# A change to a kernel

A Trainium2 kernel in raw Bass. Each change is traced through the code before it is run; then its result is given, and at the end why.

## The inputs

From the reference program:

~~~python
D_MODEL = 1024
BATCH = 1
SEQ = 512
DEPTH = 1
DEC_BATCH = 1
DEC_SEQ = 2048
PAST_LEN = 128
N_Q_HEADS = 8
N_KV_HEADS = 2
HEAD_DIM = 64
WINDOW = 128
ATTN_BLOCK = 128
GLA_HEADS = 4
GLA_HEAD_K = 64
GLA_HEAD_V = 128
GLA_GATE_RANK = 16
GLA_GATE_NORMALIZER = 16.0
GLA_CHUNK = 16
N_EXPERTS = 16
EXPERT_HIDDEN = 1024
CAPACITY_FACTOR = 2
NORM_EPS = 1e-6
ATTN_Q_WIDTH = N_Q_HEADS * HEAD_DIM
ATTN_KV_WIDTH = N_KV_HEADS * HEAD_DIM
GLA_KEY_WIDTH = GLA_HEADS * GLA_HEAD_K
GLA_VAL_WIDTH = GLA_HEADS * GLA_HEAD_V
IN_SPLITS = (ATTN_Q_WIDTH, ATTN_KV_WIDTH, ATTN_KV_WIDTH, GLA_KEY_WIDTH, GLA_KEY_WIDTH,
             GLA_VAL_WIDTH, GLA_VAL_WIDTH, GLA_GATE_RANK, GLA_GATE_RANK, D_MODEL, D_MODEL)
IN_WIDTH = (ATTN_Q_WIDTH + 2 * ATTN_KV_WIDTH + 2 * GLA_KEY_WIDTH + 2 * GLA_VAL_WIDTH
            + 2 * GLA_GATE_RANK + 2 * D_MODEL)
kernel_name = 'hybrid_swa_gla_ec_encoder'
~~~

The reference program's inputs, by name, type and shape:

~~~text
x_prompt: float32 [1, 512, 1024]
x_sample: float32 [1, 2048, 1024]
c_prompt: float32 [1, 1024]
c_sample: float32 [1, 1024]
w_ada: float32 [1, 1024, 6144]
b_ada: float32 [1, 6144]
norm_pre_mix: float32 [1, 1024]
norm_post_mix: float32 [1, 1024]
w_in: float32 [1, 1024, 4384]
attn_sink: float32 [1, 8]
gla_wa2_fwd: float32 [1, 16, 256]
gla_ba_fwd: float32 [1, 256]
gla_wa2_bwd: float32 [1, 16, 256]
gla_ba_bwd: float32 [1, 256]
gla_norm: float32 [1, 128]
w_branch_attn: float32 [1, 512, 1024]
w_branch_gla: float32 [1, 512, 1024]
w_out: float32 [1, 1024, 1024]
norm_pre_ffn: float32 [1, 1024]
norm_post_ffn: float32 [1, 1024]
w_router: float32 [1, 1024, 16]
w_gate_e: float32 [1, 16, 1024, 1024]
w_up_e: float32 [1, 16, 1024, 1024]
w_down_e: float32 [1, 16, 1024, 1024]
~~~

## The kernel

This version passes the check below. Parts that the changes do not touch are left out, as marked.

~~~python
from contextlib import ExitStack
import concourse.bass as bass
from concourse import mybir
from concourse.alu_op_type import AluOpType as ALU
ACT = mybir.ActivationFunctionType
AX = mybir.AxisListType.X
F32 = mybir.dt.float32
F32R = mybir.dt.float32r
BF16 = mybir.dt.bfloat16
I32 = mybir.dt.int32
U32 = mybir.dt.uint32
P = 128
D = 1024
KD = D // P
N_PROMPT, N_SAMPLE = 512, 2048
T = N_PROMPT + N_SAMPLE
BLK = 512
NB = T // BLK
TPB = BLK // P
# ... lines 20 to 27 left out
N_EXP, HID = 16, 1024
CAP_P, CAP_S = 2 * N_PROMPT // N_EXP, 2 * N_SAMPLE // N_EXP
CAP = CAP_P + CAP_S
WCH = 2048
# ... lines 32 to 37 left out
def wait(eng, sem, value):
    if isinstance(value, int) and value <= 0:
        return
    eng.wait_ge(sem, value)
# ... lines 42 to 47 left out
class Mem:
# ... lines 49 to 54 left out
    def sb(self, name, shape, dt=F32):
        return self.stack.enter_context(self.nc.sbuf_tensor(f"{self.name}_{name}", shape, dt))
    def ps(self, name, shape, dt=F32):
        return self.stack.enter_context(self.nc.psum_tensor(f"{self.name}_{name}", shape, dt))
    def sem(self, name):
        self.sems.append(self.held.enter_context(self.nc.semaphore(f"{self.name}_{name}")))
        return self.sems[-1]
def clear_spent(pool, K):
    if K.spent is not None:
        for sem in K.spent.sems:
# ... lines 65 to 68 left out
    K.spent = M
# ... lines 70 to 74 left out
    K.ident = K.sb("ident", [P, P])
    K.a1 = K.sb("a1", [P, NB, KD])
    K.b1 = K.sb("b1", [P, NB, KD])
    K.a2 = K.sb("a2", [P, 2, KD])
    K.b2 = K.sb("b2", [P, 2, KD])
    K.cS = K.sb("cS", [P, KD, 2])
    K.neghalf = K.sb("neghalf", [P, 32])
    K.carried = K.sem("wait_carried")
    K.spent = None
    K.w_raw = K.sb("w_raw", [P, 2, WCH])
    K.h_raw = K.sb("h_raw", [P, 3, 2, BLK])
    K.h0_stored = K.sem("h0_stored")
    K.pa_w, K.gla_w = [K.sem(f"pa_w{i}") for i in range(2)], [K.sem(f"gla_w{i}") for i in range(2)]
    K.gla_h = [K.sem(f"gla_h{i}") for i in range(3)]
    K.mix_w, K.mix_a = [K.sem(f"mix_w{i}") for i in range(2)], [K.sem(f"mix_a{i}") for i in range(2)]
def load_pa_w(sp, I, K, m):
    wv = I["w_in"][0].rearrange("(k p) n -> p k n", p=P)
    name, sem = CHUNKS[m % len(CHUNKS)], K.pa_w[m % 2]
# ... lines 93 to 127 left out
def load_mix_a(sp, K, S, b, i):
    o = S["oa" if i < 2 else "og"]
    src = o[2 * (i % 2):2 * (i % 2) + 2, :, b * BLK:(b + 1) * BLK].rearrange("c p n -> p c n")
    sp.dma_start(K.h_raw[:, i % 2], src).then_inc(K.mix_a[i % 2], 16)
def routing_memory(nc, K):
    K.gate1 = K.sb("gate1", [P, 2, D])
    K.logit = K.sb("logit", [P, NT, N_EXP])
    K.place = K.sb("place", [P, CAP_S], BF16)
    K.pos = K.sb("pos", [P, NT, N_EXP])
    K.vals = K.sb("vals", [P, NT, N_EXP, 5], BF16)
def phase_front(nc, K, I, S):
    CW, NCH = 256, 2 * D // 256
    with Mem(nc, "front") as M:
# ... lines 141 to 146 left out
        eye, pick = M.sb("eye", [P, 2, 4]), M.sb("pick", [P, 2])
# ... lines 148 to 155 left out
        bank = [pt[0], pt[1], pt[2], pa[0], pa[1], pa[2], pa[3], pt[0]]
        s_c, s_small, s_x = M.sem("c_loaded"), M.sem("small_loaded"), M.sem("x_loaded")
# ... lines 158 to 160 left out
        s_sq, s_ms, s_rstd, s_xn = M.sem("squares"), M.sem("mean_square"), M.sem("rstd"), M.sem("x_normed")
        s_t, s_ha, s_hd = M.sem("transposed"), M.sem("h_even"), M.sem("h_odd")
        with nc.Block() as block:
            @block.sync
            def _(sp):
# ... lines 166 to 175 left out
                for i in range(4):
                    sp.wait_ge(s_ha, i + 1)
                    sp.wait_ge(s_hd, i + 1)
                    src = K.h_raw[:, i] if i < 3 else h67[:]
# ... lines 180 to 323 left out
def phase_proj_attn(nc, K, I, S):
# ... lines 325 to 333 left out
    with Mem(nc, "pa") as M:
        h_raw = K.h_raw
# ... lines 336 to 366 left out
        s_c, s_z = M.sem("consts_loaded"), M.sem("wa2_zeroed")
# ... lines 368 to 383 left out
        s_x, s_hst = [M.sem(f"x_loaded{i}") for i in range(2)], [K.sem(f"h_stored{i}") for i in range(2)]
        s_sq, s_ms, s_rstd, s_xn = M.sem("squares"), M.sem("mean_square"), M.sem("rstd"), M.sem("x_normed")
# ... lines 386 to 409 left out
        with nc.Block() as block:
            @block.sync
            def _(sp):
# ... lines 413 to 415 left out
                def load_x(i):
                    wait(sp, s_hst[i % 2], 16 * (i // 2))
                    sp.dma_start(x[:, i % 2], x_rows(i)).then_inc(s_x[i % 2], 16)
# ... lines 419 to 598 left out
            def _(dve):
# ... lines 600 to 663 left out
                def norm_x(i):
                    dve.wait_ge(s_rstd, i + 1)
                    dve.tensor_scalar(x[:, i % 2], x[:, i % 2], rstd[:, 0:1], None, ALU.mult).then_inc(s_xn, 1)
# ... lines 667 to 939 left out
def phase_gla(nc, K, I, S):
# ... lines 941 to 948 left out
    WB, RING, SG = 3, 3, 4
    with Mem(nc, "gla") as M:
# ... lines 951 to 956 left out
        X = M.sb("X", [P, 2, 2, NLEV + 2, 2, P])
# ... lines 958 to 971 left out
        h_raw = K.h_raw
# ... lines 973 to 975 left out
        sg = M.sb("sg", [P, SG, BLK])
# ... lines 977 to 985 left out
        s_c, s_m, s_z = M.sem("consts_loaded"), M.sem("mask_step"), M.sem("zeroed")
# ... lines 987 to 1034 left out
        def split_h_hi(act, b, ks):
            for j in ks:
# ... lines 1037 to 1042 left out
                act.copy(h_hi[:, j], h_raw[:, i % RING, j % 2]).then_inc(d_hhi, 1)
        def split_h_lo(dve, b):
            for j in range(KD):
                i = 4 * b + j // 2
                dve.wait_ge(d_hhi, b * KD + j + 1)
                dve.tensor_tensor(h_lo[:, j], h_raw[:, i % RING, j % 2], h_hi[:, j].bitcast(F32), ALU.subtract).then_inc(d_hlo, 1)
        def ends_block(n):
            return n % 16 == 15 and n < N_U - 1
        with nc.Block() as block:
# ... lines 1052 to 1065 left out
            def _(sp):
# ... lines 1067 to 1110 left out
                with nc.allow_non_contiguous_dma(reason="a small vector onto partitions"):
                    sp.dma_start(gnorm[:], I["gla_norm"].rearrange("b p -> p b")).then_inc(s_c, 16)
# ... lines 1113 to 1119 left out
                for n in range(NBW):
# ... lines 1121 to 1126 left out
                    if n == 4:
                        for i in range(2):
                            sp.wait_ge(K.ada_stored[i], 512)
                        with nc.allow_non_contiguous_dma(reason="small vectors onto partitions"):
                            for g in range(2):
                                sp.dma_start(col[:, g].rearrange("p j k -> p (j k)"),
                                             S["ada"][g:g + 1, D:3 * D].rearrange("b (k p) -> p (b k)", p=P)).then_inc(s_col, 16)
                            sp.dma_start(bias2[:].rearrange("p j k -> p (j k)"),
                                         I["b_ada"][:, 3 * D:5 * D].rearrange("b (k p) -> p (b k)", p=P)).then_inc(s_col, 16)
# ... lines 1136 to 1168 left out
            def _(dve):
                def b_sums(n):
# ... lines 1171 to 1173 left out
                    dve.tensor_tensor_scan(B[:, u, 2:4].rearrange("p c n -> p (c n)"),
                                           keep[:, 2:4].rearrange("p c n -> p (c n)"),
                                           L[:, u, 2:4].rearrange("p c n -> p (c n)"), 0.0, ALU.mult, ALU.add).then_inc(b_B, 1)
# ... lines 1177 to 1205 left out
                def sums(t):
# ... lines 1207 to 1213 left out
                    dve.tensor_tensor_scan(B[:, u].rearrange("p c n -> p (c n)"), keep[:].rearrange("p c n -> p (c n)"),
                                           L[:, u].rearrange("p c n -> p (c n)"), 0.0, ALU.mult, ALU.add).then_inc(f_B, 1)
# ... lines 1216 to 1237 left out
                def norm(t):
# ... lines 1239 to 1241 left out
                    dve.tensor_tensor(on[:, u].rearrange("p (c f) n -> p f c n", f=2), p_o,
                                      rstd[:, u].unsqueeze(3).broadcast_to([P, 2, 2, HV]), ALU.mult).then_inc(f_on, 1)
# ... lines 1244 to 1251 left out
                def modulation():
                    dve.wait_ge(s_col, 64)
                    dve.tensor_tensor(col[:], col[:], bias2[:].unsqueeze(1).broadcast_to([P, 2, 2, KD]), ALU.add).then_inc(s_biased, 1)
# ... lines 1255 to 1303 left out
                dve.wait_ge(s_c, 16)
# ... lines 1305 to 1337 left out
            def _(act):
                def read_unit(n):
# ... lines 1340 to 1343 left out
                    act.copy(sg[:, n % SG], pd[n % 2][:]).then_inc(d_ev, 1)
# ... lines 1345 to 1417 left out
            def _(pool):
                def store_gate(n):
                    pool.wait_ge(d_ev, n + 1)
                    b, i = n // 16, n % 16
                    pool.dma_start(S["gate"][i][:, b * BLK:(b + 1) * BLK], sg[:, n % SG]).then_inc(d_st[n % SG], 16)
# ... lines 1423 to 1427 left out
                def times_k(t):
# ... lines 1429 to 1432 left out
                    pool.tensor_tensor(xk, xk, k[:, u].rearrange("p c n -> p (c n)").unsqueeze(1)
                                       .broadcast_to([P, KF + 1, 2 * P]), ALU.mult).then_inc(f_x, 1)
                def rms(t):
# ... lines 1436 to 1439 left out
                    pool.tensor_scalar(r, s2, 1.0 / HV, EPS, ALU.mult, ALU.add).then_inc(f_ms, 1)
# ... lines 1441 to 1589 left out
def phase_mix(nc, K, I, S):
    NM, NUB = 12, 24
    BANKS, RAW, WB = 5, 3, 3
    LAST = NB - 1
    with Mem(nc, "mix") as M:
        a_raw = K.h_raw
        a_hi, a_lo = M.sb("a_hi", [P, 8, BLK], F32R), M.sb("a_lo", [P, 8, BLK], F32R)
        w_third = M.sb("w_third", [P, WCH])
        w_raw = [K.w_raw[:, 0], K.w_raw[:, 1], w_third[:]]
        w_hi, w_lo = M.sb("w_hi", [P, WB, WCH], F32R), M.sb("w_lo", [P, WB, WCH], F32R)
        m_hi, m_lo = M.sb("m_hi", [P, KD, BLK], F32R), M.sb("m_lo", [P, KD, BLK], F32R)
        sg = M.sb("sg", [P, 2, 2, BLK])
        mix = M.sb("mix", [P, TPB, D])
# ... lines 1603 to 1617 stand in the diff
        s_half, s_u, s_ra, s_rd = M.sem("half_done"), M.sem("unit_done"), M.sem("unit_read_act"), M.sem("unit_read_dve")
        s_mg, s_mhi, s_mlo = M.sem("merged"), M.sem("merged_hi"), M.sem("merged_lo")
        s_q1, s_v1, s_r1 = M.sem("squares1"), M.sem("mean1"), M.sem("rstd1")
        s_x = [M.sem(f"x_loaded{i}") for i in range(2)]
        s_n, s_x1, s_q2, s_v2, s_r2 = M.sem("mix_normed"), M.sem("x1"), M.sem("squares2"), M.sem("mean2"), M.sem("rstd2")
        s_xn, s_t, s_te, s_l, s_le = M.sem("xn"), M.sem("turned"), M.sem("turned_read"), M.sem("logits"), M.sem("logits_kept")
        s_last = K.last_stored = K.sem("last_x1_stored")
        s_row, s_add, s_gate, s_g2 = M.sem("rows_spread"), M.sem("gate_biased"), M.sem("gate_made"), M.sem("gate2_stored")
        s_x1st, s_xnst = K.sem("x1_stored"), K.sem("xn_stored")
        K.x1_stored, K.xn_stored = s_x1st, s_xnst
        def width(m):
            return WCH if m % NM >= 8 else KD * P
        def group(b):
            return 0 if b == 0 else 1
# ... lines 1632 to 1636 left out
        def read(pe, u):
            v = u - BANKS
            if v < 0:
                return
            b, i = v // NUB, v % NUB
            if i < 16:
# ... lines 1643 to 1658 stand in the diff
                def load_w(g):
                    if g >= NB * NM:
                        return
                    wait(sp, s_wlo, g - RAW + 1)
                    load_mix_w(sp, I, g % NM, w_raw[g % RAW], s_w[g % RAW])
                def load_a(b, i):
                    wait(sp, s_alo, b * 4 + i - 1)
                    load_mix_a(sp, K, S, b, i)
                def load_gate(b, c):
                    g = b * KD + c
                    if g >= NB * KD:
                        return
                    wait(sp, s_mlo, g - 1)
# ... lines 1672 to 1685 stand in the diff
                load_a(0, 3)
                load_w(2)
                for i in range(4):
# ... lines 1689 to 1695 stand in the diff
                    for g in range(2):
                        sp.dma_start(gate[:, g], S["ada"][g:g + 1, 3 * n * D:(3 * n + 1) * D].broadcast_to([P, D])).then_inc(s_row, 16)
                    sp.dma_start(beside[:, 0], I["b_ada"][:, at:at + D].broadcast_to([P, D])).then_inc(s_row, 16)
                    sp.dma_start(beside[:, 1], I[("norm_post_mix", "norm_post_ffn")[n]].broadcast_to([P, D])).then_inc(s_row, 16)
                for b in range(NB):
                    for m in range(NM):
# ... lines 1702 to 1704 left out
                        if b == 0 and m == 8:
                            sp.wait_ge(s_gate, 4)
                            sp.dma_start(S["gate2"], mix[:, 0:2].rearrange("p g d -> p (g d)")).then_inc(s_g2, 16)
                        if b and m in (2, 4):
                            load_x(b - 1, (m + 2) // 2)
                        if 1 <= m < 7:
                            load_gate(b, m + 1)
                        if m >= 8 and b < LAST:
                            load_a(b + 1, m - 8)
                    load_gate(b + 1, 0)
# ... lines 1715 to 1724 stand in the diff
            def _(act):
                def split(g):
                    if g >= NB * NM:
# ... lines 1728 to 1730 left out
                    elif g >= WB:
# ... lines 1732 to 1740 left out
                def gate(g):
# ... lines 1742 to 1744 left out
                    act.activation(sg[:, g % 2], sg[:, g % 2], ACT.Sigmoid).then_inc(s_sg, 1)
                def evict(b, n, t):
                    u = b * NUB + 16 + 4 * n + t
                    act.wait_ge(s_u, u + 1)
                    if n == 0 and t == 0:
# ... lines 1750 to 1752 left out
                        wait(act, s_xn, b * TPB)
                        wait(act, s_t, b * TPB * 2)
                    act.copy(mix[:, t, n * 512:(n + 1) * 512], bank(u)[:]).then_inc(s_ra, 1)
# ... lines 1756 to 1766 stand in the diff
                def post_b(b, t):
                    for i in range(2):
                        act.wait_ge(s_t, (b * TPB + t) * 2 + i + 1)
                        if i == 0:
                            wait(act, s_l, b * TPB + t)
                        act.copy(xT[:, 4 * i:4 * i + 4], p_x[i][:]).then_inc(s_te, 1)
                def keep_hi(g):
# ... lines 1774 to 1776 left out
                    act.copy(m_hi[:, g % KD], sg[:, g % 2, 0]).then_inc(s_mhi, 1)
# ... lines 1778 to 1782 left out
                for b in range(NB):
                    for m in range(NM):
# ... lines 1785 to 1788 left out
                        if b and m in (1, 3, 5, 7):
                            post_a(b - 1, m // 2)
                        if b and m in (2, 4, 6, 8):
                            post_b(b - 1, m // 2 - 1)
                        if m < 7:
                            gate(g + 1)
                        if m >= 8 and b < LAST:
# ... lines 1796 to 1799 left out
                            for t in range(TPB):
                                evict(b, 0, t)
                        if m == 11:
# ... lines 1803 to 1811 stand in the diff
                    if g >= NB * NM:
                        return
                    dve.wait_ge(s_whi, g + 1)
# ... lines 1815 to 1817 left out
                def split_a(b, i):
                    dve.wait_ge(s_ahi, b * 4 + i + 1)
                    dve.tensor_tensor(a_lo[:, 2 * i:2 * i + 2], a_raw[:, i % 2], a_hi[:, 2 * i:2 * i + 2].bitcast(F32),
                                      ALU.subtract).then_inc(s_alo, 1)
                def merge(b, c):
                    g = b * KD + c
                    dve.wait_ge(s_sg, g + 1)
                    for j in range(2):
                        u = b * NUB + 2 * c + j
                        dve.wait_ge(s_u, u + 1)
                        dve.tensor_tensor(sg[:, g % 2, j], sg[:, g % 2, j], bank(u)[:], ALU.mult).then_inc(s_rd, 1)
                    dve.wait_ge(s_rd, 2 * g + 2)
                    dve.tensor_tensor(sg[:, g % 2, 0], sg[:, g % 2, 0], sg[:, g % 2, 1], ALU.add).then_inc(s_mg, 1)
                def keep_lo(g):
                    dve.wait_ge(s_mhi, g + 1)
                    dve.tensor_tensor(m_lo[:, g % KD], sg[:, g % 2, 0], m_hi[:, g % KD].bitcast(F32),
                                      ALU.subtract).then_inc(s_mlo, 1)
                def scale_mix(b, t):
                    n = b * TPB + t
                    dve.wait_ge(s_r1, n + 1)
                    if n == 0:
                        dve.wait_ge(s_gate, 4)
                    dve.scalar_tensor_tensor(out=mix[:, t], in0=mix[:, t], scalar=r1[:, t:t + 1],
# ... lines 1841 to 1856 stand in the diff
                split(1)
                for b in range(NB):
                    for m in range(NM):
                        if 1 <= m <= 8:
# ... lines 1861 to 1895 stand in the diff
                    pool.tensor_scalar(r, ss, 1.0 / D, EPS, ALU.mult, ALU.add).then_inc(s_v, 1)
                    pool.wait_ge(s_v, n)
                    pool.tensor_tensor(r, r, K.neghalf[:, 0:1], ALU.pow).then_inc(s_o, 1)
                def rms1(b, t):
                    n = b * TPB + t
                    pool.wait_ge(s_q1, n + 1)
                    wait(pool, s_n, n - TPB + 1)
                    rms(ss1[:, t:t + 1], r1[:, t:t + 1], s_v1, s_r1, n + 1)
                def rms2(b, t):
                    n = b * TPB + t
                    pool.wait_ge(s_q2, n + 1)
                    wait(pool, s_xn, n - TPB + 1)
                    wait(pool, s_le, n - TPB + 1)
                    rms(ss2[:, t:t + 1], r2[:, t:t + 1], s_v2, s_r2, n + 1)
# ... lines 1910 to 1916 stand in the diff
                    pool.wait_ge(s_row, 64 * (n + 1))
                    for g in range(2):
                        pool.tensor_tensor(gate[:, g], gate[:, g], beside[:, 0], ALU.add).then_inc(s_add, 1)
# ... lines 1920 to 1922 left out
                for b in range(LAST):
                    for t in range(TPB):
                        rms1(b, t)
                    for t in range(TPB):
                        n = b * TPB + t
                        add_x(pool, b, t)
                        pool.wait_ge(s_x1, n + 1)
                        pool.dma_start(S["x1"][n * P:(n + 1) * P, :], mix[:, t]).then_inc(s_x1st, 16)
# ... lines 1931 to 1942 stand in the diff
                def turn_x1(b, t):
                    n = b * TPB + t
                    pe.wait_ge(s_x1, n + 1)
                    for i in range(2):
                        wait(pe, s_te, 2 * n - 1 + i)
                        for k in range(4 * i, 4 * i + 4):
                            ins = pe.transpose(p_x[i][:, k % 4], mix[:, t, k * P:(k + 1) * P], K.ident[:])
                        ins.then_inc(s_t, 1)
# ... lines 1951 to 1964 stand in the diff
                    for j in range(2):
                        u = b * NUB + 2 * c + j
                        read(pe, u)
                        for k in range(4 * j, 4 * j + 4):
                            if c == 0:
                                pe.wait_ge(s_alo, b * 4 + k // 2 + 1)
# ... lines 1971 to 1991 left out
                for b in range(NB):
                    for m in range(NM):
                        pe.wait_ge(s_wlo, b * NM + m + 1)
                        if b and m in (2, 4, 6, 8):
# ... lines 1996 to 2010 stand in the diff
    PT = N_PROMPT // P
    STEPS = 15
    NZ = 4
    with Mem(nc, "route") as M:
# ... lines 2015 to 2029 left out
        zero = M.sb("zero", [P, NZ * D])
        p_c, p_3 = M.ps("p_c", [P, GE]), M.ps("p_3", [P, 2, 3, N_EXP])
        p_w, p_t = M.ps("p_w", [P, NT, N_EXP]), M.ps("p_t", [P, NT, N_EXP])
        s_v, s_g, s_e, s_o = M.sem("vector_step"), M.sem("consts"), M.sem("exp_done"), M.sem("order")
        s_x, s_z, s_zst = M.sem("shifted"), M.sem("zeroed"), M.sem("y_zeroed")
# ... lines 2035 to 2038 left out
        with nc.Block() as block:
# ... lines 2040 to 2047 left out
            def _(pool):
                pool.memset(ones[:], 1.0)
                pool.memset(tri[:], 1.0)
                pool.memset(cap[:, 0:N_EXP], float(CAP_P))
# ... lines 2052 to 2067 left out
            def _(act):
                act.wait_ge(s_x, 1)
# ... lines 2070 to 2094 left out
            def _(dve):
# ... lines 2096 to 2101 left out
                dve.tensor_tensor(aff[:], K.logit[:], mx[:].unsqueeze(2).broadcast_to([P, NT, N_EXP]),
                                  ALU.subtract).then_inc(s_x, 1)
# ... lines 2104 to 2159 left out
                def within(ts, cs, n):
                    return dve.tensor_tensor(sel[:, ts], rank[:, ts], need[:, cs].unsqueeze(1).broadcast_to([P, n, N_EXP]),
# ... lines 2162 to 2164 left out
                link(dve.tensor_tensor(sel[:], sel[:], ge[:], ALU.add))
                dve.tensor_copy(ge[:], sel[:]).then_inc(s_ge, 1)
                ranks(1)
                link(dve.scalar_tensor_tensor(out=rank[:], in0=rank[:], scalar=1.0, in1=sel[:], op0=ALU.add, op1=ALU.mult))
                link(dve.tensor_scalar(K.pos[:], rank[:], -1.0, None, ALU.add))
        done(K, M)
N_KEPT = 12
def final_memory(nc, K):
    K.x1 = K.sb("x1", [P, N_KEPT, D])
    K.s_x1 = K.sem("x1_kept")
    K.s_gate2 = K.sem("gate2_kept")
def phase_experts(nc, K, I, S):
    NM, NF = 12, HID // P
    ROWS = [P, P, CAP_P]
    AT = [0, P, 2 * P]
    with Mem(nc, "moe") as M:
        w_raw = K.w_raw
        w_hi, w_lo = M.sb("w_hi", [P, 2, WCH], F32R), M.sb("w_lo", [P, 2, WCH], F32R)
        xs = K.h_raw[:].rearrange("p r k n -> p r (k n)")
        h2 = M.sb("h2", [P, KD, CAP])
        x_hi, x_lo = M.sb("x_hi", [P, KD, CAP], F32R), M.sb("x_lo", [P, KD, CAP], F32R)
        sg, hd = M.sb("sg", [P, 2, CAP]), M.sb("hd", [P, 2, CAP])
        h_hi, h_lo = M.sb("h_hi", [P, NF, CAP + CAP_P], F32R), M.sb("h_lo", [P, NF, CAP_S], F32R)
        ys = M.sb("ys", [P, 3, D])
        yp = M.sb("yp", [CAP_P, 512])
# ... lines 2190 to 2195 left out
        pg = [M.ps(f"pg{i}", [P, 512]) for i in range(4)]
        pd = [M.ps(f"pd{i}", [P, 512]) for i in range(3)]
        pr = M.ps("pr", [P, 3, 5])
        s_w, s_whi, s_wlo = [M.sem(f"w_loaded{i}") for i in range(2)], M.sem("w_hi"), M.sem("w_lo")
        s_oh, s_ls, s_lc, s_ix = M.sem("one_hot"), M.sem("list_sums"), M.sem("list_step"), M.sem("list_made")
        s_ic, s_g, s_t = M.sem("idx_copied"), M.sem("gathered"), M.sem("rows_turned")
        s_h2, s_xhi, s_xlo = M.sem("h2_made"), M.sem("x_hi"), M.sem("x_lo")
# ... lines 2203 to 2208 stand in the diff
            if m < 8:
                wait(eng, s_u, e * 16 + 2 * m + 2)
            elif m % 2 == 0:
                wait(eng, s_c, e * 2 + (m - 8) // 2 + 1)
            else:
                wait(eng, s_d, e * 6 + (m - 9) // 2 * 3 + 3)
        def is_exp(e, n):
            return isinstance(e, int) and e == n
        with nc.Block() as block:
            @block.sync
            def _(sp):
# ... lines 2220 to 2222 left out
                def body(e):
                    for m in range(NM):
                        wait(sp, s_wlo, e * NM + m - 1)
                        if m < 8:
                            src = (gate, up)[m % 2][e, :, :, m // 2 * 256:m // 2 * 256 + 256]
                            dst = w_raw[:, m % 2].rearrange("p (k n) -> p k n", n=256)
                        else:
                            h, g = (m - 8) // 2, m % 2
                            src = down[e, :, 4 * g:4 * g + 4, h * 512:h * 512 + 512]
                            dst = w_raw[:, m % 2].rearrange("p (k n) -> p k n", n=512)
                        sp.dma_start(dst, src).then_inc(s_w[m % 2], 16)
# ... lines 2234 to 2236 left out
                        if is_exp(e, N_EXP - 1) and m < N_KEPT:
                            sp.dma_start(K.x1[:, m], S["x1"][m * P:(m + 1) * P, :]).then_inc(K.s_x1, 16)
# ... lines 2239 to 2242 left out
            def _(pool):
                def gather(e):
# ... lines 2245 to 2254 left out
                    for r in range(3):
                        held(pool, K)
                        pool.indirect_dma_start(out=xs[0:ROWS[r], r], out_offset=None, in_=S["xn"],
                                                in_offset=bass.IndirectOffsetOnAxis(ap=ig[0:ROWS[r], r:r + 1], axis=0))\
                            .then_inc(s_g, 16)
                def scatter(e):
# ... lines 2261 to 2263 left out
                    pool.wait_ge(s_sic, e + 1)
                    for r in range(3):
                        pool.wait_ge(s_de, e * 6 + 3 + r + 1)
# ... lines 2267 to 2272 stand in the diff
                        gather(0)
                        clear_spent(pool, K)
                    if not is_exp(e, N_EXP - 1):
# ... lines 2276 to 2280 left out
            def _(act):
# ... lines 2282 to 2293 left out
                def body(e):
# ... lines 2295 to 2300 left out
                    for m in range(NM):
                        if m + 1 < NM:
                            split(e, m + 1)
                        elif not is_exp(e, N_EXP - 1):
                            split(e + 1, 0)
                        if m < 8:
                            for i in range(2):
                                f = e * NF + m // 2 * 2 + i
                                if m % 2 == 0:
                                    act.wait_ge(s_u, e * 16 + 2 * m + i + 1)
                                    wait(act, s_hd, f - 1)
                                    act.activation(sg[:, i], pg[i][:, 0:CAP], ACT.Sigmoid).then_inc(s_sg, 1)
# ... lines 2313 to 2316 left out
                        elif m % 2 == 1:
                            for r in range(3):
# ... lines 2319 to 2322 left out
                                if r == 2:
                                    act.copy(yp[:], pd[2][CAP_P:2 * CAP_P, :]).then_inc(s_yl, 1)
                                    act.wait_ge(s_yp, e * 2 + h + 1)
                                src = yp[:] if r == 2 else pd[r][:]
# ... lines 2327 to 2333 left out
            def _(dve):
# ... lines 2335 to 2345 left out
                def make_list(e):
                    dve.wait_ge(s_ls, e + 1)
                    dve.tensor_copy(lst[:, 0:2], pr[:, 0:2])
                    dve.tensor_copy(lst[0:CAP_P, 2], pr[0:CAP_P, 2]).then_inc(s_lc, 1)
                    dve.wait_ge(s_lc, 2 * e + 2)
                    dve.tensor_tensor(lf[:, :, 0], lst[:, :, 0], lst[:, :, 1], ALU.add)
                    dve.tensor_tensor(lf[:, :, 1], lst[:, :, 2], lst[:, :, 3], ALU.add).then_inc(s_lc, 1)
# ... lines 2353 to 2356 left out
                    dve.tensor_tensor(gv[:], lf[:, :, 1], lst[:, :, 4], ALU.add).then_inc(s_ix, 1)
                def rows(e, k):
# ... lines 2359 to 2362 left out
                    dve.tensor_scalar(h2[:, k, CAP_S:CAP], pg[k % 4][:, CAP_S:CAP], K.a2[:, 0, k:k + 1], K.b2[:, 0, k:k + 1],
                                      ALU.mult, ALU.add).then_inc(s_h2, 1)
# ... lines 2365 to 2370 left out
                def body(e):
# ... lines 2372 to 2380 left out
                    for m in range(NM):
# ... lines 2382 to 2385 left out
                        if m < 8 and m % 2 == 1:
                            for i in range(2):
# ... lines 2388 to 2390 left out
                                dve.tensor_tensor(sg[:, i], sg[:, i], pg[i][:, 0:CAP], ALU.mult).then_inc(s_t1, 1)
                                dve.wait_ge(s_t1, f + 1)
                                dve.wait_ge(s_u, e * 16 + 2 * m + i + 1)
                                dve.tensor_tensor(hd[:, i], sg[:, i], pg[2 + i][:, 0:CAP], ALU.mult).then_inc(s_hd, 1)
                            for i in range(2):
# ... lines 2396 to 2399 left out
                                dve.tensor_tensor(h_hi[:, n, CAP:CAP + CAP_P], hd[:, i, CAP_S:CAP],
                                                  h_hi[:, n, CAP_S:CAP].bitcast(F32), ALU.subtract).then_inc(s_hlo, 1)
                        if more:
                            if m in (0, 2):
                                one_hot(e + 1, range(10) if m == 0 else range(10, NT))
                            elif m == 4:
                                make_list(e + 1)
                            elif m in (8, 9):
                                for k in range(4):
                                    rows(e + 1, (m - 8) * 4 + k)
                            elif m == 10:
                                x_split(e + 1)
                        if m in (9, 11):
                            n = e * 2 + (m - 9) // 2
                            dve.wait_ge(s_yl, n + 1)
                            dve.tensor_tensor(yp[:], yp[:], pd[2][0:CAP_P, :], ALU.add).then_inc(s_yp, 1)
                peeled(dve, N_EXP, body)
            @block.tensor
            def _(pe):
                def sums(e):
# ... lines 2420 to 2426 left out
                    for t in range(N_PROMPT // P):
                        ins = pe.matmul(pr[0:CAP_P, 2], oh[:, t, 0:CAP_P], K.vals[:, t, bass.ds(e, 1), :].rearrange("p a n -> p (a n)"),
                                        start=t == 0, stop=t == N_PROMPT // P - 1)
                    ins.then_inc(s_ls, 1)
                def turn(e, ks):
                    pe.wait_ge(s_g, e * 48 + 48)
                    for k in ks:
                        if k < 4:
                            wait(pe, s_hd, e * NF)
# ... lines 2436 to 2447 stand in the diff
                        pe.wait_ge(s_wlo, e * NM + m + 1)
                        if m < 8:
                            for i in range(2):
                                f = m // 2 * 2 + i
                                bank = pg[2 * (m % 2) + i]
# ... lines 2453 to 2463 left out
                        else:
                            h, g = (m - 8) // 2, m % 2
                            for r in range(3):
                                if g == 0:
                                    wait(pe, s_de, e * 6 + h * 3 + r - 2)
                                rs = slice(AT[r], AT[r] + ROWS[r])
                                for k in range(4):
# ... lines 2471 to 2474 left out
                                    if r == 2:
                                        both = h_hi[:, f, CAP_S:CAP + CAP_P]
# ... lines 2477 to 2483 left out
                            if g == 0:
                                mm.then_inc(s_c, 1)
# ... lines 2486 to 2489 left out
def phase_final(nc, K, I, S, outs):
    NY, NO = 6, 4
    with Mem(nc, "fin") as M:
# ... lines 2493 to 2496 left out
        s_q, s_v, s_r, s_m, s_o = M.sem("squares"), M.sem("mean"), M.sem("rstd"), M.sem("normed"), M.sem("made")
        s_y, s_x = [M.sem(f"y_loaded{i}") for i in range(NY)], M.sem("x1_loaded")
        with nc.Block() as block:
# ... lines 2500 to 2505 left out
            def _(act):
                for t in range(NT):
                    if t < NT - N_KEPT:
                        n = N_KEPT + t
                        act.dma_start(x1[:, t], S["x1"][n * P:(n + 1) * P, :]).then_inc(s_x, 16)
# ... lines 2511 to 2519 left out
            def _(pool):
                for t in range(NT):
                    pool.wait_ge(s_q, t + 1)
                    pool.tensor_scalar(r[:, t:t + 1], ss[:, t:t + 1], 1.0 / D, EPS, ALU.mult, ALU.add).then_inc(s_v, 1)
                    pool.wait_ge(s_v, t + 1)
                    pool.tensor_tensor(r[:, t:t + 1], r[:, t:t + 1], K.neghalf[:, 0:1], ALU.pow).then_inc(s_r, 1)
# ... lines 2526 to 2532 left out
            def _(dve):
                dve.wait_ge(K.s_gate2, 16)
                dve.wait_ge(K.s_x1, 16 * N_KEPT)
                for t in range(NT):
                    dve.wait_ge(s_r, t + 1)
# ... lines 2538 to 2543 left out
                    else:
                        dve.wait_ge(s_x, 16 * (NT - N_KEPT))
                        kept = x1[:, t - N_KEPT]
                    dve.tensor_tensor(o[:, t % NO], o[:, t % NO], kept, ALU.add).then_inc(s_o, 1)
def encoder_layer(nc, *args):
    I = dict(zip(_INS, args))
# ... lines 2550 to 2552 left out
    S = {name: scratch(name, shape) for name, shape in (
        ("hT", [NB, P, KD * BLK]), ("gate2", [P, 2 * D]), ("ada", [2, 4 * D]),
        ("gq", [2, P, T]), ("gk", [2, P, T]), ("gv", [T, 4 * P]), ("gr", [4, P, T]),
        ("la", [4, P, T]), ("oa", [4, P, T]), ("og", [4, P, T]),
        ("gate", [2 * KD, P, T]),
        ("x1", [T, D]), ("xn", [T, D]), ("y", [T, D]))}
# ... lines 2559 to 2590 left out
~~~

## The check

Each version is built for the chip and then run in the instruction-level simulator with its race detector on. The run must end, and the outputs must be finite and agree with the reference within bounds. A version can fail by a data race, a semaphore race, a deadlock, NaN or inf, wrong values, a read of memory that it has not written, or a refusal by the build. The simulator fills memory that was never written with NaN and refuses most reads of bytes that still belong to an earlier tile. The race detector takes semaphore waits and drains, with what follows from them, as order. Queue order serves between TensorE's matmuls and transposes, except in the row-tile case below; on another engine it does not order a compute instruction's write after an earlier compute instruction's read, whatever the distance. It also counts as data races, when nothing orders them, two engines on one PSUM bank and 32-partition quadrant, reads included; two matmuls from different row tiles of one tiling mode into one bank and quadrant; and two Pool instructions in which different Q7 cores both read or both write the same 16 partitions, the cores being counted from each operand's start partition. A wait on an engine's compute instruction covers its earlier compute instructions. Most reads of SBUF or PSUM bytes last written under another tensor's name are refused, padding included.

## Change 1, to the kernel above

~~~diff
--- before.py
+++ after.py
@@ -1603,15 +1603,18 @@
         x = M.sb("x", [P, 2, D])
         xn = M.sb("xn", [P, D])
         xT = M.sb("xT", [P, KD, P])
-        wr, wra = M.sb("wr", [P, KD, N_EXP]), M.sb("wra", [P, 2, KD, N_EXP])
+        wr, wra = K.pos[:, 9:17], M.sb("wra", [P, 2, KD, 32])
+        l4, pick = K.pos[:, 0:8].rearrange("p t e -> p (t e)"), K.pos[:, 8]
         rb = M.sb("rb", [P, 2, N_EXP])
         ss1, r1 = M.sb("ss1", [P, TPB]), M.sb("r1", [P, TPB])
         ss2, r2 = M.sb("ss2", [P, TPB]), M.sb("r2", [P, TPB])
         junk = M.sb("junk", [P, D], BF16)
         pu = [M.ps(f"pu{i}", [P, BLK]) for i in range(BANKS)]
         p_x = [M.ps(f"p_x{i}", [P, 4, P]) for i in range(2)]
-        p_l = M.ps("p_l", [P, N_EXP])
+        p_r = M.ps("p_r", [P, P + 2 * N_EXP])
+        p_4, p_l = p_r[:, 0:P], [p_r[:, P + i * N_EXP:P + (i + 1) * N_EXP] for i in range(2)]
         s_c, s_r = M.sem("router_loaded"), M.sem("router_step")
+        s_l4, s_lb, s_pick = M.sem("parts_kept"), M.sem("parts_summed"), M.sem("router_padded")
         s_a, s_ahi, s_alo = K.mix_a, M.sem("a_hi"), M.sem("a_lo")
         s_w, s_whi, s_wlo = K.mix_w + [M.sem("w_loaded2")], M.sem("w_hi"), M.sem("w_lo")
         s_g, s_sg = [M.sem(f"gate_loaded{i}") for i in range(2)], M.sem("gate")
@@ -1643,16 +1646,25 @@
                 pe.wait_ge(s_rd, b * 16 + i + 1)
             else:
                 pe.wait_ge(s_ra, b * 8 + i - 16 + 1)
+        def x_of(b, t):
+            if b == LAST and t >= 2:
+                return K.h_raw[:, 2 if t == 2 else 0].rearrange("p c n -> p (c n)")
+            return x[:, t % 2]
+        def xn_of(b, t):
+            if b == LAST and t:
+                return w_third[:, 0:D] if t == 3 else sg[:, t - 1].rearrange("p j n -> p (j n)")
+            return xn[:]
         def add_x(eng, b, t):
             n = b * TPB + t
             eng.wait_ge(s_n, n + 1)
             eng.wait_ge(s_x[t % 2], (b * 2 + t // 2) * 16 + 16)
-            eng.tensor_tensor(mix[:, t], mix[:, t], x[:, t % 2], ALU.add).then_inc(s_x1, 1)
+            eng.tensor_tensor(mix[:, t], mix[:, t], x_of(b, t), ALU.add).then_inc(s_x1, 1)
         def norm_x(eng, b, t):
             n = b * TPB + t
             eng.wait_ge(s_r2, n + 1)
-            wait(eng, s_xnst, n * 16)
-            eng.tensor_scalar(xn[:], mix[:, t], r2[:, t:t + 1], None, ALU.mult).then_inc(s_xn, 1)
+            if b < LAST or t == 0:
+                wait(eng, s_xnst, n * 16)
+            eng.tensor_scalar(xn_of(b, t), mix[:, t], r2[:, t:t + 1], None, ALU.mult).then_inc(s_xn, 1)
         with nc.Block() as block:
             @block.sync
             def _(sp):
@@ -1672,14 +1684,17 @@
                     sp.dma_start(sg[:, g % 2], S["gate"][2 * c:2 * c + 2, :, b * BLK:(b + 1) * BLK].rearrange("c p n -> p c n"))\
                         .then_inc(s_g[g % 2], 16)
                 def load_x(b, t):
-                    wait(sp, s_x1, b * TPB + t - 1)
+                    if b < LAST or t < 2:
+                        wait(sp, s_x1, b * TPB + t - 1)
+                    elif t == 3:
+                        sp.wait_ge(s_alo, NB * 4)
                     if b == 0:
                         sp.wait_ge(s_gate, 2)
                         src = I["x_prompt"][0][t * P:(t + 1) * P, :]
                     else:
                         at = (b - 1) * BLK + t * P
                         src = I["x_sample"][0][at:at + P, :]
-                    sp.dma_start(x[:, t % 2], src).then_inc(s_x[t % 2], 16)
+                    sp.dma_start(x_of(b, t), src).then_inc(s_x[t % 2], 16)
                 for u in range(2):
                     sp.wait_ge(K.og_stored[u], 8 * NT)
                 load_a(0, 2)
@@ -1689,7 +1704,7 @@
                     sp.wait_ge(K.gate_stored[i], 4 * 16 * NB)
                 load_gate(0, 0)
                 load_gate(0, 1)
-                sp.dma_start(wr[:], I["w_router"][0].rearrange("(k p) n -> p k n", p=P)).then_inc(s_c, 16)
+                sp.dma_start(wr, I["w_router"][0].rearrange("(k p) n -> p k n", p=P)).then_inc(s_c, 16)
                 def load_rows(n):
                     gate, beside = (K.gate1, x) if n == 0 else (mix, mix[:, 2:4])
                     at = (2 + 3 * n) * D
@@ -1715,10 +1730,10 @@
                     load_gate(b + 1, 1)
                     load_x(b, 0)
                     load_x(b, 1)
+                load_x(LAST, 2)
+                load_x(LAST, 3)
                 for t in range(TPB):
                     n = LAST * TPB + t
-                    if t >= 2:
-                        load_x(LAST, t)
                     sp.wait_ge(s_x1, n + 1)
                     sp.dma_start(S["x1"][n * P:(n + 1) * P, :], mix[:, t]).then_inc(s_last, 16)
             @block.scalar
@@ -1756,11 +1771,13 @@
                 def squares(b, t):
                     act.wait_ge(s_ra, b * 8 + 5 + t)
                     wait(act, s_q1, b * TPB + t)
+                    if b == LAST and t == 3:
+                        act.wait_ge(s_q2, LAST * TPB + 1)
                     wait(act, s_r1, (b - 1) * TPB + t + 1)
                     act.activation(junk[:], mix[:, t], ACT.Square, accum_out=ss1[:, t:t + 1]).then_inc(s_q1, 1)
                 def post_a(b, t):
                     act.wait_ge(s_x1, b * TPB + t + 1)
-                    wait(act, s_q1, b * TPB + TPB)
+                    wait(act, s_q1, b * TPB + (min(t + 3, TPB) if b == LAST else TPB))
                     wait(act, s_q2, b * TPB + t)
                     wait(act, s_r2, (b - 1) * TPB + t + 1)
                     act.activation(junk[:], mix[:, t], ACT.Square, accum_out=ss2[:, t:t + 1]).then_inc(s_q2, 1)
@@ -1803,9 +1820,14 @@
                             for t in range(TPB):
                                 evict(b, 1, t)
                                 squares(b, t)
-                for t in range(TPB):
-                    post_a(LAST, t)
-                    post_b(LAST, t)
+                                if b == LAST and t >= 2:
+                                    post_a(LAST, t - 2)
+                post_b(LAST, 0)
+                post_a(LAST, 2)
+                post_b(LAST, 1)
+                post_a(LAST, 3)
+                post_b(LAST, 2)
+                post_b(LAST, 3)
             @block.vector
             def _(dve):
                 def split(g):
@@ -1841,16 +1863,21 @@
                                              in1=K.gate1[:, group(b)], op0=ALU.mult, op1=ALU.mult).then_inc(s_n, 1)
                 def keep_logits(b, t):
                     n = b * TPB + t
+                    dve.wait_ge(s_lb, n + 1)
+                    dve.wait_ge(s_r2, n + 1)
+                    dve.scalar_tensor_tensor(out=K.logit[:, n], in0=p_l[n % 2], scalar=r2[:, t:t + 1], in1=rb[:, group(b)],
+                                             op0=ALU.mult, op1=ALU.add).then_inc(s_le, 1)
+                def keep_parts(b, t):
+                    n = b * TPB + t
                     dve.wait_ge(s_l, n + 1)
-                    dve.wait_ge(s_r2, n + 1)
-                    dve.scalar_tensor_tensor(out=K.logit[:, n], in0=p_l[:], scalar=r2[:, t:t + 1], in1=rb[:, group(b)],
-                                             op0=ALU.mult, op1=ALU.add).then_inc(s_le, 1)
+                    wait(dve, s_lb, n)
+                    dve.tensor_copy(l4, p_4).then_inc(s_l4, 1)
                 def turn_bias(g):
                     wait(dve, s_r, 3 * g)
                     dve.tensor_copy(xT[:], K.b2[:, g].unsqueeze(2).broadcast_to([P, KD, P])).then_inc(s_r, 1)
                 def keep_bias(g):
                     dve.wait_ge(s_r, 3 * g + 2)
-                    dve.tensor_copy(rb[:, g], p_l[:]).then_inc(s_r, 1)
+                    dve.tensor_copy(rb[:, g], p_l[0]).then_inc(s_r, 1)
                 split(0)
                 for i in range(4):
                     split_a(0, i)
@@ -1861,35 +1888,44 @@
                             keep_lo(b * KD + m - 1)
                         split(b * NM + m + 2)
                         if b == 0 and m == 1:
+                            dve.tensor_reduce(pick, K.ident[:].rearrange("p (j i) -> p i j", j=4)[:, 0:N_EXP], AX, ALU.add)
+                            dve.memset(wra[:], 0.0).then_inc(s_pick, 1)
+                            dve.wait_ge(s_pick, 1)
                             dve.wait_ge(s_c, 16)
                             for g in range(2):
-                                dve.tensor_tensor(wra[:, g], wr[:], K.a2[:, g].unsqueeze(2).broadcast_to([P, KD, N_EXP]),
+                                dve.tensor_tensor(wra[:, g, :, 0:N_EXP], wr, K.a2[:, g].unsqueeze(2).broadcast_to([P, KD, N_EXP]),
                                                   ALU.mult)
                             turn_bias(0)
-                        if b == 0 and m == 3:
+                        if b == 0 and m == 4:
                             keep_bias(0)
                             turn_bias(1)
-                        if b == 0 and m == 5:
+                        if b == 0 and m == 7:
                             keep_bias(1)
                         if b and m % 2 == 0 and m < 8:
                             scale_mix(b - 1, m // 2)
+                        if b and m in (3, 5, 7, 9):
+                            keep_parts(b - 1, (m - 3) // 2)
                         if b and m in (4, 6, 8, 10):
                             keep_logits(b - 1, m // 2 - 2)
                         if m < 8:
                             merge(b, m)
                         elif b < LAST:
                             split_a(b + 1, m - 8)
-                scale_mix(LAST, 0)
-                add_x(dve, LAST, 0)
-                for t in range(1, TPB):
+                for t in range(TPB):
                     scale_mix(LAST, t)
                     add_x(dve, LAST, t)
-                    norm_x(dve, LAST, t - 1)
                     if t >= 2:
-                        keep_logits(LAST, t - 2)
-                norm_x(dve, LAST, TPB - 1)
-                keep_logits(LAST, TPB - 2)
-                keep_logits(LAST, TPB - 1)
+                        keep_parts(LAST, t - 2)
+                norm_x(dve, LAST, 0)
+                keep_logits(LAST, 0)
+                keep_parts(LAST, 2)
+                norm_x(dve, LAST, 1)
+                keep_logits(LAST, 1)
+                keep_parts(LAST, 3)
+                norm_x(dve, LAST, 2)
+                keep_logits(LAST, 2)
+                keep_logits(LAST, 3)
+                norm_x(dve, LAST, 3)
             @block.gpsimd
             def _(pool):
                 def rms(ss, r, s_v, s_o, n):
@@ -1910,7 +1946,7 @@
                 def store_xn(b, t):
                     n = b * TPB + t
                     pool.wait_ge(s_xn, n + 1)
-                    pool.dma_start(S["xn"][n * P:(n + 1) * P, :], xn[:]).then_inc(s_xnst, 16)
+                    pool.dma_start(S["xn"][n * P:(n + 1) * P, :], xn_of(b, t)).then_inc(s_xnst, 16)
                 clear_spent(pool, K)
                 for n in range(2):
                     gate, beside = (K.gate1, x) if n == 0 else (mix, mix[:, 2:4])
@@ -1931,12 +1967,13 @@
                         rms2(b, t)
                         norm_x(pool, b, t)
                         store_xn(b, t)
-                rms1(LAST, 0)
-                rms1(LAST, 1)
                 for t in range(TPB):
-                    rms2(LAST, t)
-                    if t + 2 < TPB:
-                        rms1(LAST, t + 2)
+                    rms1(LAST, t)
+                    if t >= 2:
+                        rms2(LAST, t - 2)
+                rms2(LAST, 2)
+                rms2(LAST, 3)
+                for t in range(TPB):
                     store_xn(LAST, t)
             @block.tensor
             def _(pe):
@@ -1951,14 +1988,19 @@
                 def logits(b, t):
                     n = b * TPB + t
                     pe.wait_ge(s_te, 2 * n + 2)
-                    wait(pe, s_le, n)
+                    wait(pe, s_l4, n)
                     for k in range(KD):
-                        ins = pe.matmul(p_l[:], xT[:, k], wra[:, group(b), k], start=k == 0, stop=k == KD - 1)
+                        ins = pe.matmul(p_4[k % 4 * 32:k % 4 * 32 + 32], wra[:, group(b), k], xT[:, k], start=k < 4, stop=k >= 4)
                     ins.then_inc(s_l, 1)
+                def logit_sum(b, t):
+                    n = b * TPB + t
+                    pe.wait_ge(s_l4, n + 1)
+                    wait(pe, s_le, n - 1)
+                    pe.matmul(p_l[n % 2], l4, pick, start=True, stop=True).then_inc(s_lb, 1)
                 def router_bias(g):
                     pe.wait_ge(s_r, 3 * g + 1)
                     for k in range(KD):
-                        ins = pe.matmul(p_l[:], xT[:, k], wr[:, k], start=k == 0, stop=k == KD - 1)
+                        ins = pe.matmul(p_l[0], xT[:, k], wr[:, k], start=k == 0, stop=k == KD - 1)
                     ins.then_inc(s_r, 1)
                 def branches(b, c):
                     s = (b * NM + c) % WB
@@ -1996,15 +2038,20 @@
                             turn_x1(b - 1, m // 2 - 1)
                         if b and m in (3, 5, 7, 9):
                             logits(b - 1, (m - 3) // 2)
-                        if b == 0 and m in (2, 4):
-                            router_bias(m // 2 - 1)
+                        if b and m in (4, 6, 8, 10):
+                            logit_sum(b - 1, m // 2 - 2)
+                        if b == 0 and m in (3, 6):
+                            router_bias(m // 3 - 1)
                         if m < 8:
                             branches(b, m)
                         else:
                             out(b, (m - 8) // 2, m % 2)
                 for t in range(TPB):
                     turn_x1(LAST, t)
+                    if t:
+                        logit_sum(LAST, t - 1)
                     logits(LAST, t)
+                logit_sum(LAST, TPB - 1)
         done(K, M)
 def phase_route(nc, K, I, S):
     GE = 2 * N_EXP
@@ -2203,6 +2250,7 @@
         s_u, s_sg, s_t1, s_hd = M.sem("unit_done"), M.sem("sigmoid"), M.sem("silu"), M.sem("hidden")
         s_hhi, s_hlo, s_d, s_de = M.sem("hidden_hi"), M.sem("hidden_lo"), M.sem("down_done"), M.sem("down_read")
         s_c = M.sem("down_first_half")
+        s_rest = M.sem("unused_rows_zero")
         s_yl, s_yp = M.sem("prompt_low"), M.sem("prompt_sum")
         s_sic, s_sc, s_gn = M.sem("scatter_idx"), M.sem("scattered"), M.sem("g_now")
         def chunk_done(eng, e, m):
@@ -2267,6 +2315,8 @@
                         held(pool, K)
                         pool.indirect_dma_start(out=S["y"], out_offset=bass.IndirectOffsetOnAxis(ap=isc[0:ROWS[r], r:r + 1], axis=0),
                                                 in_=ys[0:ROWS[r], r], in_offset=None, compute_op=ALU.add).then_inc(s_sc, 16)
+                pool.memset(xs[CAP_P:P, 2], 0.0).then_inc(s_rest, 1)
+                pool.wait_ge(s_rest, 1)
                 def body(e):
                     if is_exp(e, 0):
                         pool.wait_ge(K.xn_stored, 16 * NT)
@@ -2436,12 +2486,12 @@
                         else:
                             pe.wait_ge(s_h2, e * KD + k - 3)
                         for r in range(3):
-                            ins = pe.transpose(pg[k % 4][:, AT[r]:AT[r] + ROWS[r]], xs[0:ROWS[r], r, k * P:(k + 1) * P],
-                                               K.ident[0:ROWS[r], 0:ROWS[r]])
+                            ins = pe.transpose(pg[k % 4][:, AT[r]:AT[r] + P], xs[:, r, k * P:(k + 1) * P], K.ident[:])
                         ins.then_inc(s_t, 1)
                 def body(e):
                     if is_exp(e, 0):
                         sums(0)
+                        pe.wait_ge(s_rest, 1)
                         turn(0, range(KD))
                     for m in range(NM):
                         s = m % 2
~~~

### Trace

1. Hunks in order.
- Allocations: `wr`, `l4`, `pick` become views of `K.pos`. `wra` is padded to 32 columns. `p_r` [P, 160] replaces `p_l` and holds `p_4` (columns 0-127) and `p_l[0]`, `p_l[1]` (columns 128-159). Semaphores `s_l4`, `s_lb`, `s_pick` are new.
- `x_of`, `xn_of`: for the last block, tiles go to `K.h_raw` slots 2 and 0, to `sg` and to `w_third`. `norm_x` drops its store wait for those.
- Sync: `load_x` waits change, and the last loads move up.
- Scalar: order of `squares`, `post_a`, `post_b` in the last block.
- Vector: `keep_parts` is new, `keep_logits` waits on `s_lb`, `pick` and the zeros are made, the tail is reordered.
- Pool: tail order, stores from `xn_of`.
- Tensor: `logits` uses four column tiles, `logit_sum` is new, `router_bias` moves to m = 3, 6.
- Experts: 64 rows of `xs` are zeroed, and transposes become 128 rows.

2. Space and shape. `p_r` is 160 × 4 = 640 bytes, one bank. Five `pu`, two `p_x` and `p_r` make eight banks. `K.pos` is [P, 20, 16]: rows 0-7 are `l4` (128 values), row 8 is `pick`, rows 9-16 are `wr`; 17 ≤ 20, and the views are disjoint. These fit.

3. Is the new arithmetic right? Each matmul has stationary `wra[:, g, k]` [128, 32] and moving `xT[:, k]` [128, 128], so its output is [32, 128] at partitions 32·(k % 4). k = 0..3 start and k = 4..7 accumulate, one group per quadrant. `pick[p, i]` sums `ident[p, 32j + i]` over j, which is 1 where p % 32 = i. `logit_sum` computes `l4.T @ pick`, [128, 16], summing the four parts. Columns 16-31 are zeroed by `dve.memset(wra[:], 0.0).then_inc(s_pick, 1)`, waited on before the products. The values agree.

4. Do the `first_mm` flags harm a neighbour in the bank? `logits(n)` with `start=k < 4` clears bits across the whole bank in each quadrant. `p_l` sums are single matmuls with `start=True, stop=True`, so nothing later accumulates on them, and the Trainium skill's PSUM page says clearing touches bits, not data. The reverse also holds: `logit_sum(n)` comes after `keep_parts(n)`, so no group of `p_4` is open. No value is lost.

5. Bank sharing between engines. `p_4` and both `p_l` lie in one bank, and every `logit_sum` and every `logits` call covers all four quadrants. `keep_logits` reads `in0=p_l[n % 2]` on 128 partitions. The old `logits` had `wait(pe, s_le, n)`, which put it after `keep_logits` of n-1. The new one has `wait(pe, s_l4, n)`, that is, after `keep_parts` of n-1 only. Does something else order `logits(n)` after `keep_logits(n-1)`?
Take b = 1, with n = 4 (t = 0) and n = 5 (t = 1).
PE: m = 3 `logits(0,0)`; m = 4 `turn_x1(0,1)`, `logit_sum(0,0)` raising `s_lb` to 5, `branches(1,4)`; m = 5 `logits(0,1)`.
DVE: m = 3 `keep_parts(0,0)`, `s_l4` = 5; m = 4 `split(18)`, `scale_mix(0,2)`, `keep_logits(0,0)`, `merge(1,4)`.
Printed waits before PE's m = 5 write: `s_wlo` ≥ 18, given by `split(17)` at DVE m = 3; `s_l4` ≥ 5, from DVE m = 3; `s_te` ≥ 12, from ACT's `post_b(0,1)`, which waits `s_t` and `s_l` ≥ 5. `read` for units 8 and 9 of the block needs only units 3 and 4, merged by DVE m = 2. All printed sources precede `keep_logits(0,0)` in the DVE queue. Parts of ACT's loop and of `branches` are left out, so this place is likely but not fully shown.

6. The tail is printed more fully. DVE runs: t = 2 ends with `keep_parts(LAST,0)`; t = 3 ends with `keep_parts(LAST,1)`; then `norm_x(LAST,0)`, `keep_logits(LAST,0)`, `keep_parts(LAST,2)`. With LAST = 4 the indices are n = 16..19.
PE runs: `turn_x1(4,1)`, `logit_sum(4,0)`, `logits(4,1)`, `turn_x1(4,2)`, `logit_sum(4,1)`, `logits(4,2)`.
`logit_sum(4,1)` has n = 17: it waits `s_l4` ≥ 18, given by `keep_parts(LAST,1)`, and `s_le` ≥ 16, given by `keep_logits` of n = 15. `keep_logits(LAST,0)` is the one that makes `s_le` 17. Hence PE writes `p_l[1]` while DVE may read `p_l[0]`: columns 144-159 against 128-143, same bank, same quadrants.
Does `turn_x1(4,2)` in front of it order it? It waits `s_x1` ≥ 19, from `add_x(LAST,2)`, and `s_te` from `post_b(LAST,1)`, which needs `s_l` of `logits(4,0)` and ACT's earlier `post_a(LAST,2)`, itself on `s_x1` and `s_q` counts. None reaches `keep_logits(LAST,0)`.
In the other direction, `keep_logits(LAST,0)` waits `s_lb` ≥ 17, which is `logit_sum(4,0)`, not `logit_sum(4,1)`; `norm_x` adds `s_r2` and `s_xnst`, both from Pool. Neither access is ordered with the other. Alternating `p_l` by columns does not separate them: the Trainium skill's PSUM page says to guard by bank × quadrant, not by address.

7. Could the tail deadlock earlier? ACT: `squares(3)` waits `s_q2` ≥ 17, from `post_a(LAST,0)`, issued after `squares(2)`. `post_a(LAST,0)` needs `s_q1` ≥ 19, met by `squares(2)`. DVE's `keep_parts(LAST,0)` at t = 2 needs `logits(4,0)`, needing `post_b(LAST,0)`, which needs `post_a(LAST,1)` and `s_x1` = 18; DVE gave that at t = 1. `keep_parts(LAST,1)` needs `post_b(LAST,1)` behind `post_a(LAST,2)`, whose `s_x1` = 19 precedes it. `logits(4,2)` needs `post_a(LAST,3)`, whose `s_x1` = 20 precedes `keep_parts(LAST,1)`. No cycle.

8. New homes for x and xn. `K.h_raw` slot 2 is not used by `a_raw[:, i % 2]`. Slot 0 is refilled after `sp.wait_ge(s_alo, NB * 4)`. `xn_of` tiles are distinct for t = 0..3, and each store waits `s_xn`. `sg` and `w_third` are last read before the last merges and splits, which PE's final units depend on, and those lead to `s_r2`.

9. Experts. `pool.memset(xs[CAP_P:P, 2], 0.0)` covers partitions 64-127, which gathers of `ROWS[2]` = 64 leave alone; PE waits `s_rest`. Output columns 320-383 lie inside the 512 of `pg` and are zeros that `rows` does not read. This closes.

10. Weighing. Numbers, space and progress hold. The fault is TensorE writing `p_r` while VectorE reads a `p_l` in the same bank and quadrants: probably already at b = 1 (`logits` of t = 1 against `keep_logits` of t = 0), and plainly in the tail (`logit_sum(4,1)` against `keep_logits(LAST,0)`). The detector is forecast to report a PSUM bank conflict.

Verdict before the run: it fails with a data race (chance of passing: 6 in 100).

### Result

The version failed with a data race.

~~~text
PsumBankConflict: PSUM bank conflict (core 0): PE WRITE(mix_p_r) and the earlier DVE READ(mix_p_r) both use PSUM bank 7, partitions 0-31, and nothing orders them: the earlier instruction is DVE instruction #2019 and engine PE is only synchronized with DVE instructions through #2015.
Prior Instruction I-18096 : DVE TensorScalarPtr wait:S[mix_rstd2]>=1 out=[dt.float32@c_logit_set:[[320, 128], [1, 16]]] in=[dt.float32@mix_p_r_set+128:[[160, 128], [1, 16]], dt.float32@mix_r2_set:[[4, 128], [1, 1]], dt.float32@mix_rb_set:[[32, 128], [1, 16]]] op0=AluOpType.mult reverse0=False op1=AluOpType.add reverse1=False apply_transpose=False is_tensor_scalar_addr=False is_scalar_tensor_tensor=True is_tensor_tensor_scan=False negate_second_output=False  update:S[mix_logits_kept]++1
Current Instruction I-19698 :  PE Matmult wait:S[mix_parts_kept]>=1 out=[dt.float32@mix_p_r_set:[[160, 32], [1, 128]]] in=[dt.float32@mix_xT_set:[[1024, 128], [1, 128]], dt.float32@mix_wra_set:[[512, 128], [1, 32]]] start_tensor_calc=True stop_tensor_calc=False tile_size=(128, 32) tile_position=(0, 0) 
~~~

## Trying a fix

Step 5 found it: `logits` waits `s_l4`, not `s_le`. The message's DVE read at `p_r+128` is `keep_logits(0, 0)`, #2019; PE, ordered only through #2015, is in `logits(0, 1)`, waiting `s_l4` ≥ 1. Step 6 names the tail's pair. The early `s_x` increments are mended too.

~~~diff
--- before.py
+++ after.py
@@ -1687,6 +1687,8 @@
                     if b < LAST or t < 2:
                         wait(sp, s_x1, b * TPB + t - 1)
-                    elif t == 3:
-                        sp.wait_ge(s_alo, NB * 4)
+                    else:
+                        sp.wait_ge(s_x[t % 2], b * 32 + 16)
+                        if t == 3:
+                            sp.wait_ge(s_alo, NB * 4)
                     if b == 0:
                         sp.wait_ge(s_gate, 2)
@@ -1916,13 +1918,14 @@
                     add_x(dve, LAST, t)
                     if t >= 2:
+                        if t == 3:
+                            keep_logits(LAST, 0)
                         keep_parts(LAST, t - 2)
                 norm_x(dve, LAST, 0)
-                keep_logits(LAST, 0)
+                keep_logits(LAST, 1)
                 keep_parts(LAST, 2)
                 norm_x(dve, LAST, 1)
-                keep_logits(LAST, 1)
+                keep_logits(LAST, 2)
                 keep_parts(LAST, 3)
                 norm_x(dve, LAST, 2)
-                keep_logits(LAST, 2)
                 keep_logits(LAST, 3)
                 norm_x(dve, LAST, 3)
@@ -1989,5 +1992,5 @@
                     n = b * TPB + t
                     pe.wait_ge(s_te, 2 * n + 2)
-                    wait(pe, s_l4, n)
+                    wait(pe, s_le, n)
                     for k in range(KD):
                         ins = pe.matmul(p_4[k % 4 * 32:k % 4 * 32 + 32], wra[:, group(b), k], xT[:, k], start=k < 4, stop=k >= 4)
~~~

`logits(n)` now follows `keep_logits(n-1)`, and `logit_sum(n)` follows it in PE's queue. The new wait alone would deadlock at `keep_parts(LAST, 1)`, so each `keep_logits` moves ahead of the next `keep_parts`; recounting ACT, Pool, PE and DVE finds no cycle. The loads of x for t = 2 and 3 now follow the increments that `add_x` counts. Left-out lines and a fault hidden behind the first one remain the risk. Chance of passing: 82 in 100.

The patched version passed the check.

The run confirms the `s_le` wait and the new tail order together; the patched version was not run on a chip. The patch cures the fault: no `logits` write can now meet a pending `keep_logits` read. It gives up that overlap, and PE again waits through `keep_logits` for `s_r2`; alternating `p_l` no longer buys any. The `s_x` hunk closes a gap read from the code, and no run tested it alone.

## Why change 1 failed

The rule that decides the case is the one for PSUM: two engines are kept apart by bank × quadrant, not by address, as the message and the Trainium skill's PSUM page have it. In the kernel before change 1, `wait(pe, s_le, n)` gave the protection. By that page a chip would be harmed if the two accesses overlapped: `PSUM_COLLISION`, mostly wrong data for the reader.

The trace in hindsight. The forecast was right. Step 5 found the reported pair, though it called it only likely, and with wrong numbers: "n = 4 (t = 0) and n = 5 (t = 1)" should be n = 0 and 1, since the calls pass b - 1 = 0. So "`s_lb` to 5" is 1, "`s_l4` = 5" and "`s_l4` ≥ 5" are 1, "`s_te` ≥ 12" is 4 and "`s_l` ≥ 5" is 1. Its doubt over left-out lines is settled: the message shows no order.

Step 6's tail pair is a real second gap by the printed waits, though no run reported it; the patched version orders it, since `logit_sum(4,1)` follows `logits(4,1)`, which waits for `keep_logits(LAST, 0)`.

Step 8 left one risk unasked: `load_x(LAST, 0)` and `load_x(LAST, 2)` both raise `s_x[0]` with no wait for `add_x` between, so a wait for 144 could be met by a mix of both. No run reported it. An increment that a wait does not count is safe when it is ordered after that wait or after the increments that it counted; the patched version supplies the second.

Step 8's sentence that `sg` and `w_third` are "last read before the last merges and splits" is also false as worded: `sg[:, 1]` is last read by `keep_lo` after the last merge, and `w_third` holds chunk 59, which the last split itself reads. Those reads raise `s_mlo` and `s_wlo`, and the order can be followed from these signals.

To carry over. When a PSUM tile gains a second region in the same bank, or a wait moves to an earlier signal, check that any two accesses to that bank and quadrant from different engines, reads included, are ordered one way or the other, whatever the columns.
